# A change to a kernel

A Trainium2 kernel in raw Bass. Each change is traced through the code before it is run; then its result is given, and at the end why.

## The inputs

From the reference program:

~~~python
D_MODEL = 1024
BATCH = 1
SEQ = 1024
DEPTH = 1
DEC_BATCH = 8
DEC_SEQ = 4
PAST_LEN = 4096
PAGE_SIZE = 128
M_HEADS = 4
M_HEAD_DIM = D_MODEL // M_HEADS
M_WIDTH = M_HEADS * M_HEAD_DIM
M_CHUNK = 128
A_HEADS = 16
A_KV_HEADS = 4
A_GROUP = A_HEADS // A_KV_HEADS
A_HEAD_DIM = D_MODEL // A_HEADS
A_Q_WIDTH = A_HEADS * A_HEAD_DIM
A_KV_WIDTH = A_KV_HEADS * A_HEAD_DIM
WINDOW = 128
ROPE_DIM = A_HEAD_DIM // 4
ROPE_THETA = 500000.0
N_GROUPS = 4
EXPERTS_PER_GROUP = 8
N_EXPERTS = N_GROUPS * EXPERTS_PER_GROUP
TOP_K = 2
EXPERT_FF = D_MODEL // 4
MOE_BLOCK = 128
EPS = 1e-6
SPLITS = (M_WIDTH, M_WIDTH, M_WIDTH, M_WIDTH, 2 * M_HEADS, A_Q_WIDTH, A_KV_WIDTH, A_KV_WIDTH, D_MODEL, D_MODEL)
IN_WIDTH = sum(SPLITS)
kernel_name = 'hybrid_mlstm_swa_hmoe_step'
_drawn_inputs = setup_inputs
def setup_inputs(seed: int = 0) -> dict:
    key = jax.random.key(seed)
    ks = jax.random.split(key, 32)
    f32 = jnp.float32
    nrm = lambda k, shape, scale: jax.random.normal(k, shape, f32) * scale
    cache_rows = min(WINDOW, PAST_LEN)
    b_if = jnp.concatenate([
        nrm(ks[8], (DEPTH, M_HEADS), 0.1),
        jnp.broadcast_to(jnp.linspace(3.0, 6.0, M_HEADS, dtype=f32), (DEPTH, M_HEADS)) + nrm(ks[9], (DEPTH, M_HEADS), 0.1),
    ], axis=-1)
    return {
        'x_prompt': nrm(ks[0], (BATCH, SEQ, D_MODEL), 1.0),
        'x_sample': nrm(ks[1], (DEC_BATCH, DEC_SEQ, D_MODEL), 1.0),
        'state_C': nrm(ks[2], (DEPTH, DEC_BATCH, M_HEADS, M_HEAD_DIM, M_HEAD_DIM), 0.05),
        'state_n': nrm(ks[3], (DEPTH, DEC_BATCH, M_HEADS, M_HEAD_DIM), 0.05),
        'state_m': nrm(ks[4], (DEPTH, DEC_BATCH, M_HEADS), 1.0),
        'cache_k': nrm(ks[5], (DEPTH, DEC_BATCH, cache_rows, A_KV_HEADS, A_HEAD_DIM), 1.0),
        'cache_v': nrm(ks[6], (DEPTH, DEC_BATCH, cache_rows, A_KV_HEADS, A_HEAD_DIM), 1.0),
        'w_in': nrm(ks[7], (DEPTH, D_MODEL, IN_WIDTH), D_MODEL ** -0.5),
        'b_if': b_if,
        'norm_mix': 1.0 + nrm(ks[10], (DEPTH, D_MODEL), 0.05),
        'mlstm_norm': 1.0 + nrm(ks[11], (DEPTH, M_WIDTH), 0.05),
        'attn_sinks': nrm(ks[12], (DEPTH, A_HEADS), 0.5),
        'w_proj_a': nrm(ks[13], (DEPTH, M_WIDTH, D_MODEL), M_WIDTH ** -0.5),
        'w_proj_b': nrm(ks[14], (DEPTH, A_Q_WIDTH, D_MODEL), A_Q_WIDTH ** -0.5),
        'w_out': nrm(ks[15], (DEPTH, D_MODEL, D_MODEL), D_MODEL ** -0.5),
        'norm_ffn': 1.0 + nrm(ks[16], (DEPTH, D_MODEL), 0.05),
        'w_group': nrm(ks[17], (DEPTH, D_MODEL, N_GROUPS), D_MODEL ** -0.5),
        'b_group': nrm(ks[18], (DEPTH, N_GROUPS), 0.01),
        'w_router': nrm(ks[19], (DEPTH, D_MODEL, N_EXPERTS), D_MODEL ** -0.5),
        'b_router': nrm(ks[20], (DEPTH, N_EXPERTS), 0.01),
        'w_gate_e': nrm(ks[21], (DEPTH, N_EXPERTS, D_MODEL, EXPERT_FF), D_MODEL ** -0.5),
        'w_up_e': nrm(ks[22], (DEPTH, N_EXPERTS, D_MODEL, EXPERT_FF), D_MODEL ** -0.5),
        'w_down_e': nrm(ks[23], (DEPTH, N_EXPERTS, EXPERT_FF, D_MODEL), EXPERT_FF ** -0.5),
        'norm_final': 1.0 + nrm(ks[24], (D_MODEL,), 0.05),
    }
def setup_inputs(seed=0):
    import zlib
    import numpy as np
    out = dict(_drawn_inputs(seed))
    spreads = {}
    factors = {'attn_sinks': 7.528, 'b_group': 3.593, 'b_router': 3.135}
    for name, (base, spread) in spreads.items():
        noise = np.random.default_rng([zlib.crc32(name.encode()), seed]).standard_normal(out[name].shape)
        drawn = base * np.exp(spread * noise) if base else spread * noise
        out[name] = jnp.asarray(drawn.astype(out[name].dtype))
    for name, factor in factors.items():
        out[name] = (out[name] * factor).astype(out[name].dtype)
    return out
~~~

## The kernel

This version passes the check below. Parts that the changes do not touch are left out, as marked.

~~~python
from contextlib import ExitStack
import numpy as np
import concourse.bass as bass
from concourse import mybir
F32 = mybir.dt.float32
F32R = mybir.dt.float32r
BF16 = mybir.dt.bfloat16
I32 = mybir.dt.int32
U32 = mybir.dt.uint32
ALU = mybir.AluOpType
ACT = mybir.ActivationFunctionType
AX = mybir.AxisListType
D = 1024
KT = D // 128
TP = 1024
NPT = TP // 128
NB, DS = 8, 4
TS = NB * DS
T = TP + TS
NT = NPT + 1
NC = 352
NG = T // NC
MH, MD = 4, 256
AH, AG, AD = 16, 4, 64
WIN = 128
NX = 4
NGRP, EPG, NE, FF = 4, 8, 32, 256
CW = 256
CHUNK = KT * CW
NOVER = (2 * T) // 128
NBLK = NE + NOVER
# ... lines 32 to 47 left out
def rows(t):
    return 128 if t < NPT else TS
def build(nc, x_prompt, x_sample, state_C, state_n, state_m, cache_k, cache_v, w_in, b_if, norm_mix,
# ... lines 51 to 59 left out
    x2_d = nc.dram_tensor("x2_scratch", (T, D), F32, kind="Internal").ap()
# ... lines 61 to 63 left out
    yp = y_prompt[0]
    ys_out = y_sample.rearrange("b t d -> (b t) d")
# ... lines 66 to 73 left out
    with ctx:
        def sem(name):
            return ctx.enter_context(nc.semaphore(name))
        def alloc(stack, name, shape, dt=F32):
            return stack.enter_context(nc.sbuf_tensor(name, shape, dt))
# ... lines 79 to 90 left out
        def C(name, p=128):
            o, w = OFF[name]
            return cst[0:p, o:o + w]
        s1 = ExitStack()
        with s1:
# ... lines 96 to 139 left out
            with sc_:
                nd = alloc(sc_, "nd", [128, NT, MD + 1])
# ... lines 142 to 182 left out
        with s3:
            a3 = lambda n, s, dt=F32: alloc(s3, n, s, dt)
# ... lines 185 to 190 stand in the diff
                mixT = b3("mixT", [128, KT, T])
                sgt = [b3(f"sgt{i}", [128, T]) for i in range(2)]
                tmp3 = b3("tmp3", [128, NC])
        s4 = ExitStack()
        with s4:
# ... lines 196 to 201 left out
            with s4a:
                b4 = lambda n, s, dt=F32: alloc(s4a, n, s, dt)
                x2 = b4("x2", [128, NT, D])
                s4n = ExitStack()
                with s4n:
# ... lines 207 to 214 stand in the diff
                LE = b4("LE", [128, NT, NE])
                m8 = b4("m8", [128, NT, 8])
                i8 = b4("i8", [128, NT, 8], U32)
                v8 = b4("v8", [128, NT, 8])
                j8 = b4("j8", [128, NT, 8], U32)
# ... lines 220 to 225 stand in the diff
                R = b4("R", [128, NT + 1, NE])
                RO = b4("RO", [128, 2, NT, NE])
# ... lines 228 to 234 stand in the diff
                ovf = b4("ovf", [1, 2, NOVER])
# ... lines 236 to 242 stand in the diff
                stg = stage + [c4(f"stg{i}", [128, CHUNK]) for i in range(4)]
                xg = [c4(f"xg{i}", [128, D]) for i in range(2)]
                xh = [c4(f"xh{i}", [128, KT, 128], F32R) for i in range(2)]
                xl = [c4(f"xl{i}", [128, KT, 128], F32R) for i in range(2)]
                ixs = [c4(f"ixs{i}", [128, 1], I32) for i in range(2)]
                dxs = [c4(f"dxs{i}", [128, 1], I32) for i in range(2)]
                sg_ = c4("sg_", [128, FF])
                hh = c4("hh", [128, FF])
# ... lines 251 to 263 stand in the diff
        WL = [w[:, :] for w in wlo] + [fl[:, i * CHUNK:(i + 1) * CHUNK] for i in range(4)]
        pb = [ctx.enter_context(nc.psum_tensor(f"pb{i}", [128, 512], F32)) for i in range(4)]
        pw = ctx.enter_context(nc.psum_tensor("pw", [128, 2, 512], F32))
        pq = ctx.enter_context(nc.psum_tensor("pq", [128, 2, 512], F32))
# ... lines 268 to 275 left out
        ld_x = [sem(f"ld_x{i}") for i in range(NX)]
# ... lines 277 to 346 left out
        ld_n = sem("ld_n")
        f_sg = sem("f_sg")
        f_gn = sem("f_gn")
        f_mu = sem("f_mu")
        f_tr = sem("f_tr")
# ... lines 352 to 354 left out
        q_sg = sem("q_sg")
# ... lines 356 to 358 left out
        mx_lo = sem("mx_lo")
# ... lines 360 to 367 left out
        st_h = [sem(f"st_h{i}") for i in range(2)]
        n_tr = sem("n_tr")
        n_tc = sem("n_tc")
        n_lg = sem("n_lg")
        n_lc = sem("n_lc")
        init_r = sem("init_r")
        r_v = sem("r_v")
# ... lines 375 to 382 stand in the diff
        e_xh = sem("e_xh")
        e_xl = sem("e_xl")
# ... lines 385 to 395 left out
        f_o = sem("f_o")
        st_f = [sem(f"st_f{i}") for i in range(NX)]
# ... lines 398 to 418 left out
        def tok(t):
            return slice(t * 128, t * 128 + rows(t))
# ... lines 421 to 428 left out
        def LX2(t):
            if t < 2:
                return ld_q[0], 16 * KT + 32
            if t < 5:
                return ld_q[1], 16 * KT + 48
# ... lines 434 to 440 stand in the diff
        def _(sp):
# ... lines 442 to 448 left out
            for t in range(NT):
                if t >= NX:
                    sp.wait_ge(x_n, t - NX + 1)
                sp.dma_start(xt[t % NX][0:rows(t), :], xrows(t)).then_inc(ld_x[t % NX], 16)
                if t == 0:
                    sp.dma_start(gB[:, :], norm_mix.to_broadcast([128, D])).then_inc(ld_c, 16)
# ... lines 455 to 490 left out
            sp.dma_start(sinks[:, :], attn_sinks.to_broadcast([128, AH])).then_inc(ld_a, 16)
            def qkv(dst, src, sem_):
# ... lines 493 to 496 left out
                sp.dma_start(dst[:, ZK:ZO], src[:, ZK:ZO]).then_inc(sem_, 16)
            for i in range(4):
                for b in range(2):
                    sp.wait_ge(X_tr, BL(i, b - 2))
                    qkv(X[b], zt_d[tok(2 * i + b), :], ld_X[b])
                    if i == 1 and b == 0:
# ... lines 503 to 507 left out
                        for cache, dst in ((cache_k, kc), (cache_v, vc)):
                            sp.dma_start(dst[:, :, :], cache[0].rearrange("b w g d -> w b (g d)")).then_inc(ld_b, 16)
# ... lines 510 to 524 left out
            sp.dma_start(tng[:, :], mlstm_norm.to_broadcast([128, D])).then_inc(ld_n, 16)
            for n in range(2 * NT):
# ... lines 527 to 529 left out
                if n >= NX:
                    sp.wait_ge(f_tr, n - NX + 1)
                sp.dma_start(tin[n % NX][0:rows(t), :], (hm_d, o_d)[p][tok(t), :]).then_inc(ld_t[n % NX], 16)
# ... lines 533 to 535 left out
                if t == NT - 1:
                    for k in range(KT):
                        r = KT * p + k
                        if r >= 2:
                            sp.wait_ge(q_ev, 3 * (r - 1))
                        sp.dma_start(sgt[r % 2][:, :], zg_d[r * 128:(r + 1) * 128, :]).then_inc(ld_q[r % 2], 16)
# ... lines 542 to 550 stand in the diff
                sp.dma_start(wr[:, :, 0:NGRP], w_group[0].rearrange("(k p) n -> p k n", p=128)).then_inc(ld_r, 16)
                sp.dma_start(wr[:, :, NGRP:NGRP + NE], w_router[0].rearrange("(k p) n -> p k n", p=128)).then_inc(ld_r, 16)
            sp.dma_start(rb[:, 0:NGRP], b_group.to_broadcast([128, NGRP])).then_inc(ld_r, 16)
            sp.dma_start(rb[:, NGRP:NGRP + NE], b_router.to_broadcast([128, NE])).then_inc(ld_r, 16)
# ... lines 555 to 558 left out
            for t in range(NT):
                sp.wait_ge(o_ev, 3 * NT + t + 1)
                sp.dma_start(x2_d[tok(t), :], x2[0:rows(t), t, :]).then_inc(st_x, 16)
# ... lines 562 to 569 left out
            sp.wait_ge(r_v, R_END)
            sp.wait_ge(st_x, 16 * NT)
            for i in range(2):
# ... lines 573 to 582 stand in the diff
                    used_ = sp.value_load(ovt[0:1, 0, bass.ds(j, 1)], min_val=0, max_val=1)
                    e_ = sp.value_load(ovt[0:1, 1, bass.ds(j, 1)], min_val=0, max_val=NE - 1)
                    with sp.If(used_ > 0):
                        expert_weights(e_, 0, j * 3 + (N_MOE + 3 * NE), 3)
                    with sp.Else():
                        sp.nop()
            with sp.Else():
                sp.nop()
# ... lines 591 to 607 stand in the diff
        def _(pe):
            for s in (m_s1, m_qc, m_nu, m_cu, u_cu, w_use, X_tr, a_s, a_pt, a_pv,
# ... lines 610 to 698 left out
            def s3(h, b):
                if b == 0:
                    pe.wait_ge(m_kb, h + 2)
                    pe.wait_ge(m_ce, K(h, NPT - 1))
# ... lines 703 to 707 left out
            def gate_columns():
                pe.wait_ge(gv_r, 1)
                for t in range(NT):
                    if t >= 2:
                        pe.wait_ge(gq_c, t - 1)
                    pe.transpose(AB[t % 2][0:rows(t), 0:128], gq[:, tok(t)], ident).then_inc(gq_t, 1)
                pe.wait_ge(gq_c, NT)
# ... lines 715 to 863 left out
            TB = [[pb[2], pb[3]], [pw[:, 0, :], pw[:, 1, :]]]
            pe.wait_ge(b_v, 2)
            for p in range(2):
                def transposed(t):
# ... lines 868 to 874 left out
                    transpose_tile(tin[n % NX], rows(t), TB[n % 2]).then_inc(f_tr, 1)
# ... lines 876 to 890 left out
            for c in range(4):
                for t in range(NT + 3 if c == 3 else NT):
                    q = NT * c + t
                    if t < NT:
# ... lines 895 to 898 left out
                        if c == 0:
                            pe.wait_ge(mx_lo, t + 1)
# ... lines 901 to 910 left out
                    if c == 3 and t >= 3:
                        u = t - 3
                        if u == 0:
                            pe.wait_ge(ld_r, 80)
                        pe.wait_ge(n_tc, u + 1)
# ... lines 916 to 922 stand in the diff
            pe.wait_ge(n_lc, NT)
            pe.matmul(pq[:, 0, 0:NT * NE], C("ustrict"), A[:, :, :].rearrange("p t e -> p (t e)"),
                      start=True, stop=False)
# ... lines 926 to 932 stand in the diff
            pe.wait_ge(r_v, R_END)
            def transposes_x(e, par, k):
                pe.wait_ge(e_x[par], k * 16 + 16)
# ... lines 936 to 1014 left out
        def _(act):
# ... lines 1016 to 1020 left out
            def copy(out, in_, scale=1.0):
                return act.activation(out, in_, ACT.Copy, scale=scale)
            def split_hi(n, st, sl, lds, back=2):
                act.wait_ge(ld_w[st], lds)
                act.wait_ge(w_use, W(n - back))
                copy(WH[sl], stg[st][:, :]).then_inc(w_hi, 1)
# ... lines 1027 to 1029 left out
            for t in range(NT + 2):
                if t < NT:
                    act.wait_ge(ld_x[t % NX], 16 * (t // NX + 1))
# ... lines 1033 to 1037 left out
                if t >= 2:
                    u = t - 2
                    act.wait_ge(x_t, u + 1)
                    for g in range(2):
                        i_ = copy(aTh[:, 4 * g:4 * g + 4, tok(u)],
                                  XB[u % 3][g].rearrange("p (a b) -> p a b", a=4)[:, :, 0:rows(u)])
                    i_.then_inc(x_hi, 1)
                if t == 2:
                    act.wait_ge(ld_g, 64)
                    copy(wifh[:, :, :], wif[:, :, :]).then_inc(gw_h, 1)
            split_hi(0, 0, 0, lds(0))
            for g in range(NG):
# ... lines 1050 to 1052 left out
                copy(gf[:, gsl], ZB[(g + 1) % 2][32:36, 0:NC]).then_inc(z_ev, 1)
# ... lines 1054 to 1065 left out
            def m_step(h, c):
# ... lines 1067 to 1071 left out
                if c < NT - 1:
                    act.wait_ge(m_cu, K(h, prev(c)))
                    copy(kw[c % 2][:, :], b[:, 256:512], scale=hcol[:, c, 3:4]).then_inc(m_kw, 1)
# ... lines 1075 to 1085 left out
            with act.Fori(0, MH) as h:
                split_hi(h * 4 + 1, 1, 1, lds(1, h, 4))
                for j in range(12):
                    m, ft, n_ = j // 6, j % 6 // 3, j % 3
                    act.wait_ge(z_mm, h * 30 + (G_M + 1 + j))
                    dst = (qT, kT)[m][:, ft, n_ * NC:(n_ + 1) * NC]
                    copy(dst, ZB[j % 2][:, 0:NC], scale=(1.0, MD ** -0.5)[m]).then_inc(z_ev, 1)
# ... lines 1093 to 1100 left out
                for j in range(18):
                    t, n = j % 9, rows(j % 9)
                    act.wait_ge(z_mm, h * 30 + (G_M + 13 + j))
                    if j < 9:
                        copy(v1[0:n, t, 0:MD], ZB[j % 2][0:n, 0:CW]).then_inc(z_ev, 1)
                    else:
                        act.wait_ge(z_st[t % 2], zst_h(h, t))
                        copy(zo[t % 2][0:n, :], ZB[j % 2][0:n, 0:CW]).then_inc(z_ev, 1)
# ... lines 1109 to 1116 left out
                    if j >= 9:
                        square(h, j - 9)
                        act.wait_ge(z_ev, h * 30 + (G_M + 13 + j))
                        act.dma_start(zt_d[tok(t), bass.ds(h * CW, CW)], zo[t % 2][0:n, :]).then_inc(z_st[t % 2], 16)
            with act.Fori(0, 3) as i:
                split_hi(i * 2 + (N_D + 1), 1, 1, lds(N_D + 1, i, 2))
                for j in range(18):
# ... lines 1124 to 1126 left out
                    copy(zo[j % 2][0:n, :], ZB[j % 2][0:n, 0:CW]).then_inc(z_ev, 1)
# ... lines 1128 to 1132 left out
            def filler_out(i, b, f):
                act.wait_ge(z_mm, i * 12 + (G_G + 6 * b + f + 1))
                act.wait_ge(zg_st[f % 2], i * 96 + 16 * (3 * b + f // 2 + 1))
                copy(go[f % 2][:, :], ZB[f % 2][:, 0:NC]).then_inc(z_ev, 1)
# ... lines 1137 to 1139 left out
            def exps(i, b, u):
# ... lines 1141 to 1144 left out
                for e in range(2):
                    h = 2 * u + e
                    i_ = act.activation(Pm[u % 2][:, e, :], Sm[u % 2][:, e, :], ACT.Exp, bias=nmx[:, h:h + 1],
                                        accum_out=den[:, h:h + 1])
                i_.then_inc(a_e, 1)
# ... lines 1150 to 1152 left out
            with act.Fori(0, NPT // 2) as i:
                for b in range(2):
# ... lines 1155 to 1159 left out
                    copy(kTs[b][:, :, :], pw[:, 0, 0:256].rearrange("p (j t) -> p j t", j=2)).then_inc(X_ev, 1)
# ... lines 1161 to 1169 left out
            for k in range(4):
                i_ = copy(kTc[:, :, 2 * k:2 * k + 2, :].rearrange("p g b w -> p b g w"),
                          pb[k][:, :].rearrange("p (b g w) -> p b g w", b=2, g=2))
            i_.then_inc(b_a, 1)
# ... lines 1174 to 1177 left out
            copy(kTn[:, :, :], pw[:, 0, 256:320].rearrange("p (g t) -> p g t", g=2)).then_inc(b_a, 1)
# ... lines 1179 to 1182 left out
            TB = [[pb[2], pb[3]], [pw[:, 0, :], pw[:, 1, :]]]
            for p in range(2):
                split_hi(N_PA + 4 * p + 1, 1, 1, lds(N_PA + 4 * p + 1))
                for t in range(NT + 1):
# ... lines 1187 to 1191 left out
                    if t >= 1:
                        u, k = n - 1, rows(t - 1)
                        act.wait_ge(f_tr, u + 1)
                        if u == NT:
                            act.wait_ge(q_mm, 24)
                        for g in range(2):
                            i_ = copy(aTh[:, 4 * g:4 * g + 4, tok(t - 1)],
                                      TB[u % 2][g].rearrange("p (a b) -> p a b", a=4)[:, :, 0:k]
                                      if u % 2 else TB[0][g][:, :].rearrange("p (a b) -> p a b", a=4)[:, :, 0:k])
                        i_.then_inc(f_hi, 1)
                for r in range(KT * p, KT * (p + 1)):
                    act.wait_ge(ld_q[r % 2], 16 * (r // 2 + 1))
                    act.activation(sgt[r % 2][:, :], sgt[r % 2][:, :], ACT.Sigmoid).then_inc(q_sg, 1)
# ... lines 1205 to 1210 left out
            for t in range(NT):
                copy(aTh[:, :, tok(t)], mixT[:, :, tok(t)]).then_inc(mx_hi, 1)
            for c in range(3):
                split_hi(N_WO + c + 1, (c + 1) % 2, (c + 1) % 2, lds(N_WO + c + 1))
            for t in range(NT + 1):
                if t < NT:
                    n = rows(t)
                    act.wait_ge(o_ev, 3 * NT + t + 1)
                    if t >= 2:
                        act.wait_ge(n_h, t - 1)
                        act.wait_ge(n_tr, t - 1)
                        act.wait_ge(st_h[t % 2], 16 * (t // 2))
                    act.activation(h2[t % 2][0:n, :], x2[0:n, t, :], ACT.Square,
                                   accum_out=ssum[0:n, t:t + 1]).then_inc(n_sq, 1)
# ... lines 1225 to 1235 stand in the diff
                split_hi(N_MOE + m, m, m, lds(N_MOE + m))
            act.wait_ge(r_v, 1)
# ... lines 1238 to 1242 left out
            def split_one(par, k, n, m, back):
# ... lines 1244 to 1246 left out
                copy(WH[s], stg[s][:, :]).then_inc(w_hi, 1)
# ... lines 1248 to 1250 left out
            def x_high(e, par):
                act.wait_ge(e_xt, E(e))
                for g in range(2):
                    i_ = copy(xh[par][:, 4 * g:4 * g + 4, :], TB[0][g][:, :].rearrange("p (a b) -> p a b", a=4))
                i_.then_inc(e_xh, 1)
            def h_high(e):
                act.wait_ge(e_ht, E(e))
                copy(hTh[:, :, :], pb[0][:, 0:256].rearrange("p (a b) -> p a b", a=2)).then_inc(e_hi, 1)
            def y_out(e, par, k):
                act.wait_ge(e_y, E(e))
                act.wait_ge(st_y[par], k * 16 + 16)
                copy(yo[par][:, :].rearrange("p (a n) -> p a n", a=2), pq[:, :, :]).then_inc(e_yc, 1)
# ... lines 1263 to 1272 left out
            act.wait_ge(r_v, R_END)
# ... lines 1274 to 1307 left out
        def _(ve):
# ... lines 1309 to 1313 left out
            def split_lo(n, st, sl):
                ve.wait_ge(w_hi, n + 1)
                ve.tensor_tensor(WL[sl], stg[st][:, :], WH[sl].bitcast(F32), ALU.subtract).then_inc(w_lo, 1)
# ... lines 1317 to 1336 left out
            for t in range(NT + 3):
# ... lines 1338 to 1343 left out
                if t >= 3:
                    u = t - 3
                    ve.wait_ge(x_hi, u + 1)
                    for g in range(2):
                        i_ = ve.tensor_tensor(aTl[:, 4 * g:4 * g + 4, tok(u)],
                                              XB[u % 3][g].rearrange("p (a b) -> p a b", a=4)[:, :, 0:rows(u)],
                                              aTh[:, 4 * g:4 * g + 4, tok(u)].bitcast(F32), ALU.subtract)
                    i_.then_inc(x_lo, 1)
# ... lines 1352 to 1356 left out
            def gates():
# ... lines 1358 to 1397 left out
                ve.tensor_tensor(seq(g2), mpre[:, 1, :].unsqueeze(2).to_broadcast([MH, NB, DS]),
                                 seq(gM), ALU.subtract).then_inc(gv_s, 1)
                ve.tensor_tensor(chk(gf), chk(gi), chk(gM)[:, :, 127:128].to_broadcast([MH, NPT, 128]),
# ... lines 1401 to 1413 stand in the diff
                ve.wait_ge(hp_o, h + 1)
                ve.wait_ge(st_pc, h * 32 + 16)
                ve.tensor_scalar(nmh[:, :], nmrow[:, :], cst[0:MH, bass.ds(h + OFF["ident"][0], 1)], None,
                                 ALU.mult)
                for q in range(4):
                    i_ = ve.tensor_copy(hcol[:, :, q:q + 1], gcol[:, :, bass.ds(h + 32 * q, 1)])
# ... lines 1420 to 1425 left out
                ve.nop().then_inc(h_set, 1)
# ... lines 1427 to 1434 left out
            def numer(h, c):
# ... lines 1436 to 1440 left out
                ve.tensor_tensor(nd[0:n, c, :], pq[0:n, 0, 0:MD + 1], t1[0:n, :], ALU.add).then_inc(m_nd, 1)
# ... lines 1442 to 1471 left out
            with ve.Fori(0, MH) as h:
                split_lo(h * 4 + 1, 1, 1)
                with ve.If(h < 1):
# ... lines 1475 to 1482 stand in the diff
                                          C("bmq").rearrange("p (b t) -> p b t", b=NB), ALU.mult)
                i_.then_inc(m_qm, 1)
                split_lo(h * 4 + 3, 1, 1)
# ... lines 1486 to 1505 left out
            def rope(x, n, cs, sn):
# ... lines 1507 to 1510 left out
                r_ = [rp[0:n, k, :, :] for k in range(4)]
# ... lines 1512 to 1539 left out
            def outputs(i, b, g):
# ... lines 1541 to 1550 left out
                ve.tensor_tensor(ot[b][:, g * 256:(g + 1) * 256].rearrange("p (j d) -> p j d", j=4),
                                 pq[:, g % 2, :].rearrange("p (j d) -> p j d", j=4)[:, :, lo:lo + AD],
                                 rden[:, hs].unsqueeze(2).to_broadcast([128, 4, AD]), ALU.mult).then_inc(a_oe, 1)
# ... lines 1554 to 1593 left out
            for p in range(4):
                ve.tensor_copy(sPT[:, p, 0:2, :], pb[p][:, 0:256].rearrange("p (k t) -> p k t", k=2))
                i_ = ve.tensor_copy(sPT[0:TS, p, 2, :], pb[p][0:TS, 256:384])
            i_.then_inc(b_v, 1)
# ... lines 1598 to 1603 left out
            ve.tensor_tensor(so[:, :, :], pq[:, 0, 0:256].rearrange("p (k d) -> p k d", k=4),
                             rden[:, 0:4].unsqueeze(2).to_broadcast([128, 4, AD]), ALU.mult).then_inc(b_v, 1)
            TB = [[pb[2], pb[3]], [pw[:, 0, :], pw[:, 1, :]]]
            def gated(t):
                k, x = rows(t), tin[t % NX]
                ve.wait_ge(f_gn, t + 1)
                ve.wait_ge(f_sg, t + 1)
                ve.tensor_tensor(x[0:k, :], x[0:k, :], tmo[t % NX][0:k, :], ALU.mult).then_inc(f_mu, 1)
            for p in range(2):
                split_lo(N_PA + 4 * p + 1, 1, 1)
                for t in range(NT + 1):
# ... lines 1615 to 1617 left out
                    if t >= 1:
                        u, k = n - 1, rows(t - 1)
                        ve.wait_ge(f_hi, u + 1)
                        for g in range(2):
                            bank = TB[u % 2][g] if u % 2 else TB[0][g][:, :]
                            i_ = ve.tensor_tensor(aTl[:, 4 * g:4 * g + 4, tok(t - 1)],
                                                  bank.rearrange("p (a b) -> p a b", a=4)[:, :, 0:k],
                                                  aTh[:, 4 * g:4 * g + 4, tok(t - 1)].bitcast(F32), ALU.subtract)
                        i_.then_inc(f_lo, 1)
                for c in range(4):
                    for f in range(6):
# ... lines 1629 to 1631 left out
                        ve.wait_ge(q_sg, r + 1)
# ... lines 1633 to 1640 left out
                        if f == 1 and c > 0:
                            n = N_PA + 4 * p + c + 1
                            split_lo(n, n % 2, n % 2)
            for t in range(NT):
                ve.wait_ge(mx_hi, t + 1)
                ve.tensor_tensor(aTl[:, :, tok(t)], mixT[:, :, tok(t)], aTh[:, :, tok(t)].bitcast(F32), ALU.subtract
# ... lines 1647 to 1652 stand in the diff
            def logits(t):
                n = rows(t)
                ve.wait_ge(n_lg, t + 1)
                ve.tensor_tensor(LG[0:n, t, 0:NGRP], pq[0:n, t % 2, 0:NGRP], rb[0:n, 0:NGRP], ALU.add)
# ... lines 1657 to 1682 left out
            def bc(a, shape, *at):
                for k in at:
                    a = a.unsqueeze(k)
                return a.to_broadcast(shape)
            gidx, w2, dv, xv_, pg, nm = (r1[:, k, :] for k in range(6))
            io = C("iota")
# ... lines 1689 to 1712 left out
            ve.tensor_tensor(dv, v8[:, :, 1], v8[:, :, 0], ALU.subtract).then_inc(r_v, 1)
# ... lines 1714 to 1717 left out
            for k in range(2):
                ve.tensor_tensor(O[:, k, :, :], bc(io[:, 0:NE], [128, NT, NE], 1), bc(ee[:, k, :], [128, NT, NE], 2),
                                 ALU.is_equal)
            ve.drain()
            for k in range(2):
                ve.tensor_tensor(O[:, k, :, :], O[:, k, :, :], bc(C("valid"), [128, NT, NE], 2), ALU.mult)
# ... lines 1724 to 1735 stand in the diff
            ve.tensor_scalar(w2, xv_, 1.0, None, ALU.add)
            ve.drain()
# ... lines 1738 to 1741 left out
            ve.tensor_tensor(wgt[:, 1, :], wgt[:, 0, :], xv_, ALU.mult)
            ve.wait_ge(r_p, 1)
# ... lines 1744 to 1749 stand in the diff
            ov, incl, base, seen = (cnt[:, k, :] for k in range(4))
            ve.tensor_reduce(ov, cmp8[:, :, :], AX.X, ALU.add)
            slv = lambda k: sl[:, k, :]
            r_, b_, q_, rr, blk, t0, mq, place = (slv(k) for k in range(8))
# ... lines 1754 to 1761 left out
            ve.tensor_tensor(seen, seen, R[:, NT, :], ALU.subtract)
            ve.tensor_reduce(q_, cmpq[:, :, :], AX.X, ALU.add)
# ... lines 1764 to 1770 stand in the diff
            ve.tensor_tensor(RO[:, :, :, :], O[:, :, :, :], seen.unsqueeze(1).unsqueeze(1).to_broadcast(
                [128, 2, NT, NE]), ALU.mult)
            e_ = ee[:, :, :].rearrange("p k t -> p (k t)")
            ve.scalar_tensor_tensor(out=t0, in0=b_, scalar=float(NE - 1), in1=q_, op0=ALU.add, op1=ALU.add)
# ... lines 1775 to 1778 left out
            ve.tensor_tensor(t0, t0, mq, ALU.mult)
            ve.drain()
# ... lines 1781 to 1803 stand in the diff
                             ALU.is_le)
            ve.tensor_scalar(ovf[:, 0, :], io[0:1, 0:NOVER], incl[0:1, NE - 1:NE], None, ALU.is_lt)
# ... lines 1806 to 1820 left out
            ve.nop().then_inc(r_v, 1)
# ... lines 1822 to 1830 left out
            def x_low(e, par):
                ve.wait_ge(e_xh, E(e))
                for g in range(2):
                    i_ = ve.tensor_tensor(xl[par][:, 4 * g:4 * g + 4, :],
                                          TB[0][g][:, :].rearrange("p (a b) -> p a b", a=4),
                                          xh[par][:, 4 * g:4 * g + 4, :].bitcast(F32), ALU.subtract)
                i_.then_inc(e_xl, 1)
# ... lines 1838 to 1861 left out
            with ve.If(any_ > 0):
                with ve.Fori(0, NOVER) as j:
# ... lines 1864 to 1870 left out
                    with ve.Else():
                        ve.nop()
# ... lines 1873 to 1879 stand in the diff
                    ve.wait_ge(ld_x[t % NX], LXF(t))
                    ve.wait_ge(f_y[t % NX], 32 * (t // NX + 1))
                    for k, y in enumerate((y1, y2)):
                        i_ = ve.scalar_tensor_tensor(out=x[0:n, :], in0=y[t % NX][0:n, :],
# ... lines 1884 to 1886 left out
                            ve.drain()
                    i_.then_inc(f_a, 1)
# ... lines 1889 to 1894 stand in the diff
                    ve.wait_ge(n_sq, NT + t + 1)
                    ve.tensor_scalar(msq[0:rows(t), t:t + 1], ssum[0:rows(t), t:t + 1], 1.0 / D, EPS,
                                     ALU.mult, ALU.add).then_inc(n_ms, 1)
        @block.gpsimd
        def _(gp):
# ... lines 1900 to 1915 left out
            with gp.Fori(0, MH) as h:
                gp.wait_ge(m_ce, K(h, NPT - 1))
# ... lines 1918 to 1936 left out
                gp.dma_start(hm_d[0:TP, bass.ds(h * MD, MD)].rearrange("(t p) e -> p t e", p=128),
                             nd[:, 0:NPT, 0:MD]).then_inc(st_hm, 16)
                gp.dma_start(hm_d[TP:T, bass.ds(h * MD, MD)], nd[0:TS, NPT, 0:MD]).then_inc(st_hm, 16)
# ... lines 1940 to 1950 left out
            def times_norm(t):
                gp.wait_ge(ld_t[t % NX], LDT(t))
                x = tin[t % NX][0:rows(t), :]
                gp.tensor_tensor(x, x, tng[0:rows(t), :], ALU.mult).then_inc(f_gn, 1)
            gp.wait_ge(ld_n, 16)
# ... lines 1956 to 1963 left out
            for t in range(NT + 1):
# ... lines 1965 to 1969 left out
                if t >= 1:
# ... lines 1971 to 1976 stand in the diff
                gp.wait_ge(e_xt, E(e - 2))
                gp.tensor_copy(ixs[par][:, :], column(0, e)
                               ).then_inc(e_ix, 1)
                gp.wait_ge(e_ix, e + 1)
                gp.sem_inc(carry[2], 1)
                gp.indirect_dma_start(out=xg[par][:, :], out_offset=None, in_=h2_d,
                                      in_offset=bass.IndirectOffsetOnAxis(ap=ixs[par][:, 0:1], axis=0),
                                      bounds_check=T - 1, oob_is_err=False).then_inc(e_x[par], 16)
# ... lines 1985 to 1992 left out
            gp.wait_ge(r_v, R_END)
# ... lines 1994 to 2004 stand in the diff
                store_y(2 * i, 0)
                gather(2 * i + 4, 0)
# ... lines 2007 to 2102 left out
~~~

## The check

Each version is built for the chip and then run in the instruction-level simulator with its race detector on. The run must end, and the outputs must be finite and agree with the reference within bounds. A version can fail by a data race, a semaphore race, a deadlock, NaN or inf, wrong values, a read of memory that it has not written, or a refusal by the build. The simulator fills memory that was never written with NaN and refuses most reads of bytes that still belong to an earlier tile.

## Change 1, to the kernel above

~~~diff
--- before.py
+++ after.py
@@ -185,6 +185,7 @@
             s3b = ExitStack()
             with s3b:
                 b3 = lambda n, s, dt=F32: alloc(s3b, n, s, dt)
+                b3("pad3", [128, 2 * NBLK + 4 * NT + 2 * NOVER + 32])
                 tng = b3("tng", [128, D])
                 tt = [b3(f"tt{i}", [128, D]) for i in range(2 * NX)]
                 tin, tmo = tt[0::2], tt[1::2]
@@ -207,8 +208,10 @@
                     gF = alloc(s4n, "gF", [128, D])
                     h2 = [alloc(s4n, f"h2{i}", [128, D]) for i in range(2)]
                 OR = b4("OR", [128, 2 * NT, 128])
-                b4("rest", [128, 3 * D - 2 * NT * 128])
-                h2T = b4("h2T", [128, KT, 128])
+                emp = b4("emp", [128, 2, NBLK])
+                cmp8 = b4("cmp8", [128, NE, 8])
+                b4("rest", [128, 3 * D - 2 * NT * 128 - 2 * NBLK - 8 * NE])
+                h2T = [b4(f"h2T{i}", [128, KT, 128]) for i in range(2)]
                 wr = b4("wr", [128, KT, 128])
                 rb = b4("rb", [128, 36])
                 LG = b4("LG", [128, NT, 8])
@@ -220,6 +223,9 @@
                 r1 = b4("r1", [128, 16, NT])
                 gmk = b4("gmk", [128, NT, NGRP])
                 ee = b4("ee", [128, 2, NT])
+                smk = b4("smk", [128, NE, NT])
+                Ae = b4("Ae", [128, NE, NT])
+                cum = b4("cum", [128, NE, NT])
                 O = b4("O", [128, 2, NT, NE])
                 A = b4("A", [128, NT, NE])
                 Ac = b4("Ac", [128, NT + 1, NE])
@@ -228,7 +234,6 @@
                 onesf = b4("onesf", [128, 128])
                 cnt = b4("cnt", [128, 4, NE])
                 thr = b4("thr", [128, 8])
-                cmp8 = b4("cmp8", [128, NE, 8])
                 cmpq = b4("cmpq", [128, 2 * NT, 8])
                 ge = b4("ge", [128, NT, NGRP])
                 sl = b4("sl", [128, 8, 2 * NT])
@@ -236,7 +241,6 @@
                 cmp = b4("cmp", [1, NOVER, NE])
                 OB = b4("OB", [128, 2 * NT, 2, NBLK])
                 big = b4("big", [128, 1])
-                emp = b4("emp", [128, 2, NBLK])
             s4b = ExitStack()
             with s4b:
                 c4 = lambda n, s, dt=F32: alloc(s4b, n, s, dt)
@@ -251,13 +255,13 @@
                 hTh = c4("hTh", [128, 2, 128], F32R)
                 hTl = c4("hTl", [128, 2, 128], F32R)
                 yo = [c4(f"yo{i}", [128, D]) for i in range(2)]
+                xr = [c4(f"xr{i}", [128, D]) for i in range(NX)]
             s4c = ExitStack()
             with s4c:
                 d4 = lambda n, s, dt=F32: alloc(s4c, n, s, dt)
-                xr = [d4(f"xr{i}", [128, D]) for i in range(NX)]
+                gE = d4("gE", [128, D])
                 y1 = [d4(f"y1{i}", [128, D]) for i in range(NX)]
                 y2 = [d4(f"y2{i}", [128, D]) for i in range(NX)]
-                gE = d4("gE", [128, D])
         fh = aTh[:, :, :].rearrange("p k t -> p (k t)")
         fl = aTl[:, :, :].rearrange("p k t -> p (k t)")
         WH = [w[:, :] for w in whi] + [fh[:, i * CHUNK:(i + 1) * CHUNK] for i in range(4)]
@@ -375,8 +379,8 @@
         r_a = sem("r_a")
         r_p = sem("r_p")
         st_x = sem("st_x")
+        e_ix = sem("e_ix")
         m_end = sem("m_end")
-        e_ix = sem("e_ix")
         e_dx = sem("e_dx")
         e_x = [sem(f"e_x{i}") for i in range(2)]
         e_xt = sem("e_xt")
@@ -434,7 +438,7 @@
             return ld_x2, 16 * (NT - 5)
         def E(e):
             return e + (1 + AHEAD)
-        R_END = 4
+        R_END = 5
         def LW(par, k, m):
             return k * 16 + (16 + (16 * (N_MOE // 2) if 3 * par + m < 2 else 0))
         @block.sync
@@ -542,9 +546,11 @@
                         if k % 2 == 1:
                             c = k // 2 + 2
                             weights(N_PA + 4 * p + c, cols(proj[p + c // 4], (c % 4) * CW))
-            sp.wait_ge(mx_lo, NT)
+            sp.wait_ge(f_tr, 2 * NT)
+            sp.wait_ge(q_sg, 2 * KT)
             for t in range(NT):
                 sp.dma_start(x2[0:rows(t), t, :], xrows(t)).then_inc(LX2(t)[0], 16)
+            sp.wait_ge(mx_lo, NT)
             sp.dma_start(gF[:, :], norm_ffn.to_broadcast([128, D])).then_inc(ld_r, 16)
             sp.wait_ge(init_r, 1)
             with nc.allow_non_contiguous_dma(reason="36 columns"):
@@ -573,10 +579,17 @@
                 sp.wait_ge(st_h[i], 16 * ((NT + 1 - i) // 2))
             sp.wait_ge(w_lo, W(N_MOE - 1))
             expert_weights(0, 0, N_MOE, 3, ms=[2])
+            sp.wait_ge(e_x[0], 16)
             with sp.Fori(0, NE // 2 - 1) as i:
                 expert_weights(2 * i + 1, 1, i * 6 + (N_MOE + 3), 6)
                 expert_weights(2 * i + 2, 0, i * 6 + (N_MOE + 6), 6)
             expert_weights(NE - 1, 1, N_MOE + 3 * (NE - 1), 6)
+            def x_again(t):
+                if t >= NX:
+                    sp.wait_ge(st_f[t % NX], 16 * (t // NX))
+                sp.dma_start(xr[t % NX][0:rows(t), :], x2_d[tok(t), :]).then_inc(ld_x[t % NX], 16)
+            for t in range(NX):
+                x_again(t)
             any_ = sp.value_load(ovt[0:1, 0, 0:1], min_val=0, max_val=1)
             with sp.If(any_ > 0):
                 with sp.Fori(0, NOVER) as j:
@@ -591,17 +604,12 @@
                 sp.nop()
             sp.wait_ge(m_end, 1)
             sp.dma_start(gE[:, :], norm_final.unsqueeze(0).to_broadcast([128, D])).then_inc(ld_n, 16)
-            for t in range(-NX, NT):
-                if t >= 0:
-                    sp.wait_ge(f_o, t + 1)
-                    dst = yp[tok(t), :] if t < NPT else ys_out
-                    sp.dma_start(dst, xr[t % NX][0:rows(t), :]).then_inc(st_f[t % NX], 16)
-                u = t + NX
-                if u < NX or (t >= 1 and u - 1 < NT):
-                    u = u if u < NX else u - 1
-                    if u >= NX:
-                        sp.wait_ge(st_f[u % NX], 16 * (u // NX))
-                    sp.dma_start(xr[u % NX][0:rows(u), :], x2_d[tok(u), :]).then_inc(ld_x[u % NX], 16)
+            for t in range(NT):
+                sp.wait_ge(f_o, t + 1)
+                dst = yp[tok(t), :] if t < NPT else ys_out
+                sp.dma_start(dst, xr[t % NX][0:rows(t), :]).then_inc(st_f[t % NX], 16)
+                if 1 <= t <= NT - NX:
+                    x_again(t + NX - 1)
             for i in range(NX):
                 sp.wait_ge(st_f[i], 16 * ((NT - 1 - i) // NX + 1))
         @block.tensor
@@ -916,7 +924,7 @@
                         if u >= 2:
                             pe.wait_ge(n_lc, u - 1)
                         for k in range(KT):
-                            mm = pe.matmul(pq[0:rows(u), u % 2, 0:128], h2T[:, k, 0:rows(u)], wr[:, k, :],
+                            mm = pe.matmul(pq[0:rows(u), u % 2, 0:128], h2T[u % 2][:, k, 0:rows(u)], wr[:, k, :],
                                            start=(k == 0), stop=(k == KT - 1))
                         mm.then_inc(n_lg, 1)
             pe.wait_ge(r_v, 2)
@@ -926,7 +934,8 @@
             pe.matmul(pq[:, 0, 0:NT * NE], onesf[:, :], Ac[:, 0:NT, :].rearrange("p t e -> p (t e)"),
                       start=False, stop=True)
             pe.matmul(pq[:, 1, 0:NE], onesf[:, :], Ac[:, NT, :], start=True, stop=True).then_inc(r_p, 1)
-            pe.wait_ge(r_v, 3)
+            pe.wait_ge(r_v, 4)
+            pe.wait_ge(f_gn, NT + 1)
             for a in range(2 * NT):
                 mm = pe.matmul(pw[:, 0, 0:2 * NBLK], OR[:, a, :], OB[:, a, :, :].rearrange("p k b -> p (k b)"), start=(a == 0), stop=(a == 2 * NT - 1))
             mm.then_inc(r_p, 1)
@@ -1225,11 +1234,11 @@
                 if t >= 1:
                     u = t - 1
                     act.wait_ge(n_tr, u + 1)
-                    if u >= 1:
-                        act.wait_ge(n_lg, u)
+                    if u >= 2:
+                        act.wait_ge(n_lg, u - 1)
                     for g in range(2):
                         bank = TB[u % 2][g] if u % 2 else TB[0][g][:, :]
-                        i_ = copy(h2T[:, 4 * g:4 * g + 4, 0:rows(u)],
+                        i_ = copy(h2T[u % 2][:, 4 * g:4 * g + 4, 0:rows(u)],
                                   bank.rearrange("p (a b) -> p a b", a=4)[:, :, 0:rows(u)])
                     i_.then_inc(n_tc, 1)
             for m in range(2):
@@ -1401,13 +1410,14 @@
                                  ALU.subtract)
                 ve.tensor_tensor(seq(gf), seq(gi), seq(gM)[:, :, DS - 1:DS].to_broadcast([MH, NB, DS]),
                                  ALU.subtract).then_inc(gv_s, 1)
+            def gate_columns():
                 ve.wait_ge(gi_r, 3)
                 ve.nop().then_inc(gv_r, 1)
                 for t in range(NT):
                     ve.wait_ge(gq_t, t + 1)
                     ve.tensor_copy(gcol[0:rows(t), t, :], AB[t % 2][0:rows(t), 0:128]).then_inc(gq_c, 1)
                 ve.drain()
-                ve.memset(nd[:, :, :], 0.0)
+                ve.memset(nd[:, NT - 1, :], 0.0)
                 ve.drain()
             def head_set(h):
                 ve.wait_ge(m_t1, M(h, -1))
@@ -1475,8 +1485,12 @@
                     gates()
                 with ve.Else():
                     ve.nop()
+                split_lo(h * 4 + 2, 0, 0)
+                with ve.If(h < 1):
+                    gate_columns()
+                with ve.Else():
+                    ve.nop()
                 head_set(h)
-                split_lo(h * 4 + 2, 0, 0)
                 ve.wait_ge(z_ev, h * 30 + (G_M + 12))
                 for d in range(2):
                     i_ = ve.tensor_tensor(qTm[:, d, :, :], qT[:, d, TP:T].unsqueeze(1).to_broadcast([128, NB, TS]),
@@ -1647,6 +1661,8 @@
                                  ).then_inc(mx_lo, 1)
             ve.wait_ge(mx_lo, NT)
             ve.memset(wr[:, :, :], 0.0).then_inc(init_r, 1)
+            ve.memset(smk[:, :, 1:NT], 1.0)
+            ve.memset(smk[:, :, 0:1], 0.0)
             ve.memset(LG[:, :, :], -3e38)
             ve.memset(LE[:, :, :], 0.0)
             ve.memset(onesf[:, :], 1.0)
@@ -1724,12 +1740,13 @@
             ve.memset(Ac[:, 0, :], 0.0)
             ve.drain()
             ve.tensor_tensor(A[:, :, :], O[:, 0, :, :], O[:, 1, :, :], ALU.add)
-            ve.drain()
-            for t in range(NT):
-                i_ = ve.tensor_tensor(Ac[:, t + 1, :], Ac[:, t, :], A[:, t, :], ALU.add)
-                if t < NT - 1:
-                    ve.drain()
-            i_.then_inc(r_v, 1)
+            ve.tensor_tensor(Ae[:, :, :], O[:, 0, :, :].rearrange("p t e -> p e t"),
+                             O[:, 1, :, :].rearrange("p t e -> p e t"), ALU.add)
+            ve.drain()
+            flat = lambda a: a[:, :, :].rearrange("p e t -> p (e t)")
+            ve.tensor_tensor_scan(flat(cum), flat(smk), flat(Ae), 0.0, ALU.mult, ALU.add)
+            ve.drain()
+            ve.tensor_copy(Ac[:, 1:NT + 1, :], cum[:, :, :].rearrange("p e t -> p t e")).then_inc(r_v, 1)
             ve.tensor_scalar(thr[:, :], io[:, 0:8], 128.0, 128.0, ALU.mult, ALU.add)
             ve.wait_ge(r_a, 1)
             ve.tensor_reduce(pg, ge[:, :, :], AX.X, ALU.add)
@@ -1744,6 +1761,8 @@
             ve.tensor_copy(R[:, 0:NT, :], pq[:, 0, 0:NT * NE].rearrange("p (t e) -> p t e", t=NT))
             ve.tensor_copy(R[:, NT, :], pq[:, 1, 0:NE])
             ve.drain()
+            for k in range(2):
+                ve.wait_ge(st_h[k], 16 * ((NT + 1 - k) // 2))
             ve.tensor_tensor(cmp8[:, :, :], bc(R[:, NT, :], [128, NE, 8], 2), bc(thr[:, :], [128, NE, 8], 1), ALU.is_gt)
             ve.tensor_tensor(RO[:, :, :, :], O[:, :, :, :], bc(R[:, 0:NT, :], [128, 2, NT, NE], 1), ALU.mult)
             ve.drain()
@@ -1764,7 +1783,8 @@
             ve.drain()
             ve.tensor_tensor(RO[:, :, :, :], O[:, :, :, :], base.unsqueeze(1).unsqueeze(1).to_broadcast(
                 [128, 2, NT, NE]), ALU.mult)
-            ve.scalar_tensor_tensor(out=rr, in0=q_, scalar=-128.0, in1=r_, op0=ALU.mult, op1=ALU.add)
+            ve.scalar_tensor_tensor(out=rr, in0=q_, scalar=-128.0, in1=r_, op0=ALU.mult, op1=ALU.add
+                                    ).then_inc(r_v, 1)
             ve.drain()
             ve.tensor_reduce(b_, ro, AX.X, ALU.add)
             ve.drain()
@@ -1781,23 +1801,20 @@
             ve.tensor_tensor(blk, t0, e_, ALU.add)
             ve.drain()
             ve.tensor_reduce(place, ro, AX.X, ALU.add)
-            for k in range(2):
-                ve.wait_ge(st_h[k], 16 * ((NT + 1 - k) // 2))
-            ve.tensor_tensor(OR[:, :, :], bc(io, [128, 2 * NT, 128], 1), bc(rr, [128, 2 * NT, 128], 2), ALU.is_equal)
-            for k in range(2):
-                ve.tensor_tensor(OB[:, :, k, :], bc(io[:, 0:NBLK], [128, 2 * NT, NBLK], 1),
-                                 bc(blk, [128, 2 * NT, NBLK], 2), ALU.is_equal)
+            ve.tensor_tensor(OB[:, :, 0, :], bc(io[:, 0:NBLK], [128, 2 * NT, NBLK], 1),
+                             bc(blk, [128, 2 * NT, NBLK], 2), ALU.is_equal)
             ve.drain()
             ve.tensor_tensor(place, place, r_, ALU.add)
             ve.drain()
             ve.scalar_tensor_tensor(out=t0.rearrange("p (k t) -> p k t", k=2), in0=place.rearrange(
                 "p (k t) -> p k t", k=2), scalar=1.0, in1=bc(C("valid"), [128, 2, NT], 1), op0=ALU.add, op1=ALU.mult)
+            ve.drain()
+            ve.tensor_tensor(OB[:, :, 1, :], OB[:, :, 0, :], bc(t0, [128, 2 * NT, NBLK], 2), ALU.mult)
+            ve.drain()
             ob = OB[:, :, 0, :].rearrange("p (k t) b -> p k t b", k=2)
             for k in range(2):
-                ve.tensor_tensor(ob[:, k], ob[:, k], bc(C("tokid"), [128, NT, NBLK], 2), ALU.mult)
-            ve.drain()
-            ve.tensor_tensor(OB[:, :, 1, :], OB[:, :, 1, :], bc(t0, [128, 2 * NT, NBLK], 2), ALU.mult
-                             ).then_inc(r_v, 1)
+                i_ = ve.tensor_tensor(ob[:, k], ob[:, k], bc(C("tokid"), [128, NT, NBLK], 2), ALU.mult)
+            i_.then_inc(r_v, 1)
             ve.tensor_copy(slot[:, :, :].rearrange("p k t -> p (k t)"), place)
             ve.tensor_scalar(big[:, :], C("tokid")[:, 0:1], float(2 ** 17), None, ALU.add)
             ve.tensor_tensor(cmp[:, :, :], bc(incl[0:1], [1, NOVER, NE], 1), bc(io[0:1, 0:NOVER], [1, NOVER, NE], 2),
@@ -1873,7 +1890,6 @@
             with ve.Else():
                 ve.nop()
                 ve.nop()
-            ve.wait_ge(ld_n, 32)
             for t in range(NT + 1):
                 if t < NT:
                     n, x = rows(t), xr[t % NX]
@@ -1889,6 +1905,8 @@
                 if t >= 1:
                     u, n, x = t - 1, rows(t - 1), xr[(t - 1) % NX]
                     ve.wait_ge(n_rs, NT + u + 1)
+                    if u == 0:
+                        ve.wait_ge(ld_n, 32)
                     ve.scalar_tensor_tensor(out=x[0:n, :], in0=x[0:n, :], scalar=rstd[0:n, u:u + 1],
                                             in1=gE[0:n, :], op0=ALU.mult, op1=ALU.mult).then_inc(f_o, 1)
                 if t < NT:
@@ -1971,6 +1989,12 @@
                     u = t - 1
                     gp.wait_ge(n_h, u + 1)
                     gp.dma_start(h2_d[tok(u), :], h2[u % 2][0:rows(u), :]).then_inc(st_h[u % 2], 16)
+            gp.wait_ge(r_v, 3)
+            for k in range(2):
+                gp.wait_ge(st_h[k], 16 * ((NT + 1 - k) // 2))
+            gp.tensor_tensor(OR[:, :, :], C("iota").unsqueeze(1).to_broadcast([128, 2 * NT, 128]),
+                             sl[:, 3, :].unsqueeze(2).to_broadcast([128, 2 * NT, 128]), ALU.is_equal
+                             ).then_inc(f_gn, 1)
             def column(k, e):
                 return idx[:, k, e:e + 1] if isinstance(e, int) else idx[:, k, bass.ds(e, 1)]
             def gather(e, par):
@@ -1994,11 +2018,10 @@
             gp.wait_ge(st_x, 16 * NT)
             for i in range(2):
                 gp.wait_ge(st_h[i], 16 * ((NT + 1 - i) // 2))
-            for x in xg:
-                gp.memset(x[:, :], 0.0)
-            gp.drain()
-            gather(0, 0)
-            gather(1, 1)
+            for e in range(2):
+                gp.memset(xg[e][:, :], 0.0)
+                gp.drain()
+                gather(e, e)
             gather(2, 0)
             with gp.Fori(0, NE // 2 - 2) as i:
                 gather(2 * i + 3, 1)
~~~

### Trace

1. Hunks in order.
 - `pad3` is added at the head of s3b; it moves tng, tt, mixT, sgt, tmp3.
 - `emp` and `cmp8` move up beside OR, over the gF/h2 region; `h2T` becomes two buffers.
 - `smk`, `Ae`, `cum` are added; the old `cmp8` and `emp` places go.
 - `xr` moves from s4c to s4b; `gE` goes first in s4c.
 - The `e_ix` declaration moves; `R_END` goes 4 to 5.
 - sp: x2 loads wait on `f_tr` 2*NT and `q_sg` 2*KT, and `mx_lo` NT comes after them.
 - sp: wait `e_x[0]` 16; `x_again` for 0..3 before the overflow part; the final loop is rewritten.
 - pe: `h2T[u % 2]`; waits `r_v` 4 and `f_gn` NT+1.
 - act: the `n_lg` wait is relaxed.
 - ve: `gate_columns` is split from `gates`; nd memset is narrowed; split_lo moves.
 - ve: smk memsets, scan, st_h waits moved, new r_v increment, OB rebuilt, ld_n wait moved.
 - gp: OR is built on gpsimd with an `f_gn` increment; xg memset and gathers are interleaved.

2. Sizes. NT=9, NOVER=2112//128=16, NBLK=48. OR is 2304 floats per partition. `emp` takes 96, `cmp8` 256, and `rest` = 3072-2304-96-256 = 416, positive. The sum stays 3072 floats, which equals gF plus two h2.
 `pad3` = 96+36+32+32 = 196 floats. The growth after h2T is 1024 (h2T) + 3*288 = 864, minus 352 for the removed cmp8/emp, so 1536 floats or 6 KiB. s4b gains xr, 4*1024 floats = 16 KiB. The allocation total cannot be formed because stage, cst and other parts are left out.

3. Does the x2 load start too early? x2 (9*1024 floats) is at the start of s4a. It may overlie s3b's pad3, tng, tt[0..7] and then mixT. pad3+tng+tt = 196+1024+8192 = 9412 floats, against x2's 9216. If s4a and s3b start at related offsets, x2 ends inside tt and never reaches mixT, which explains the pad: lines 196-201 shift it by fixed amounts. The formula 2*NBLK+4*NT+2*NOVER+32 resembles s4-level buffers: idx-like [128,2,NBLK]=96, slot and wgt [2,NT] each, together 36, ovt 2*NOVER=32, and 32 more. So x2 starts below 196 and ends below 9412, before mixT's start. The sizes fit. Last uses of tng/tt: tng read by gp `times_norm` before `f_gn`, which precedes `f_mu`, then the transpose with `f_tr`. `f_tr` 2*NT = 18 covers both passes, because transposes run one per n over 2*NT.

4. Does tmo have a reader beyond `f_tr`? `gated` reads tmo and then increments f_mu, which the transpose awaits. `q_sg` 2*KT = 16 covers sigmoid on sgt, and act order places tmo's sigmoids before it. The sgt loads are issued by sp itself. That closes it.
 LX2 semaphores: `ld_q[0]` counts 16*KT then x2 loads. ld_q[0] gets 8 sgt loads = 128 = 16*KT, and t<2 adds 32. Act waits `ld_q[r%2] >= 16*(r//2+1)`, last 128. Could x2's increments on ld_q meet an sgt wait early? ve readers of sgt wait on q_sg. That closes it; this is what the q_sg wait is for. `ld_x2` is fresh.

5. gF over h2's neighbourhood is loaded after `mx_lo` NT, and it lies beyond x2 over mixT; mixT's last readers are the act copy (before mx_lo) and ve mx_lo. smk, written by ve after `ve.wait_ge(mx_lo, NT)`, lies further on, over mixT/sgt/tmp3 or beyond. sgt and tmp3 have ve as last reader, and act's sigmoid precedes. The pre-existing memsets of LG share that guard.

6. `h2T` pair: the act copy for u writes `h2T[u%2]`. Its last reader is matmul u-2, whose `n_lg` reaches u-1. For u=2 the wait is n_lg>=1; for u=8 it is 7. u=0 and 1 are new buffers over mixT, read last before mx_lo; act began this after o_ev > 3*NT. pe waits `n_tc` u+1. Wait `n_lc` u-1 guards the pq halves. Closed.

7. `gate_columns` on ve. pe runs its own `gate_columns`, waiting `gv_r` 1, and its placement is left out; the printed pe code already defines it as a function. ve now does split_lo(h*4+2) first, which needs `w_hi` h*4+3. Act's split_hi of that load is in lines 1093-1100, not shown, after some j of the copies; it does not need head_set. If pe's gate_columns comes earlier than the matmuls which feed that split_hi, pe waits on gv_r, issued only after split_lo(2), which needs act's split_hi(2), which waits `w_use` W(0) and perhaps some z_ev. W(0) is the use of the m=0 weights, in j 0..5 or so. The pe call position is hidden. Its def stands after s3 and before the M loop, with the call unseen. The kernel file is the old one where pe's call is fixed and unchanged; before, ve did gates including columns, then head_set, then split_lo(2). If pe's call sits before work for chunk 2, the order is fine when it follows group 1 or weight 0. The call most naturally sits within the h loop, under If(h<1), after the q and k matmuls. The AB banks it uses cannot be traced. No printed line settles it.
 split_lo(2) before head_set: WL[0] must be free. Its act split_hi waits `w_use` W(0), so old use is complete. That closes it.

8. nd memset narrowed to `nd[:, NT-1, :]`. nd tiles 0..7 are written in full by `numer` with n=128 for t<8, columns 0..MD inclusive: `nd[0:n, c, :]` from pq 0:MD+1. Tile 8 has only 32 rows written, so its other rows need the memset. It is covered. The memset comes before the first numer on the same engine, with drains.

9. Scan. Ae is [e,t]; smk is 0 at t=0 and 1 elsewhere. state = smk*state + Ae, so cum[e,t] is the inclusive prefix per expert. Ac[t+1] = cum[.,t]; Ac[0]=0. Equal to the old loop. The flat views are contiguous, each 288 elements. The smk memsets write disjoint columns and were followed by later drains. Ae reads O, written with a drain before. A and Ae are both complete at the drain. The copy increments r_v, becoming 2, and pe reads A and Ac. A finished before the drain. Ac[:,0] was memset before a drain. All closed. PE reads smk nowhere.

10. r_v counts: 1 (dv), 2 (Ac), 3 (rr), 4 (OB), 5 (final nop). Act waits `r_v` 1; R_END=5. pe waits 4 before OB reading. gp waits 3 for sl[:,3,:], which is rr, index 3 in the unpack r_,b_,q_,rr. Correct. Does the old r_v 3 have another waiter among the printed lines? Only pe. Then `r_p` increments: 1 after counts, 2 after the placement matmul.

11. OR on gpsimd: SBUF inputs iota and sl, output SBUF, F32; legal. Existing waits: st_h 16*5 and 16*4 for the h2 region; gF's readers are earlier than n_h, and h2's act/pe accesses end before n_lg. h2 tile reads by pe transpose precede n_tr and so n_lc and r_v 2. `f_gn`: 18 in times_norm? `gp.tensor_tensor(...).then_inc(f_gn, 1)` is waited by `gated(t)`: `f_gn >= t+1`, and only for p=0 (hm), since t is 0..8. So f_gn ends at 9 = NT, and NT+1 = 10 is right. OR readers: pe only. During OR, does ve write sl? ve writes b_, t0, mq, place, blk, none of them rr. The data is ordered by the wait.

12. cmp8 now lies over the h2/gF space: `emp` and `cmp8` follow OR at 2304..2656, inside h2's second buffer. ve's cmp8 write waits for st_h first. ve, pe and act accesses to h2 are complete because r_p 1 follows n_lc NT. The old place of the waits had OR after; now they precede cmp8. `emp` is written later on ve. s4b is a sibling stack after s4a: does c4 memory overlay s4a? stg and xg lie over x2 or OR. Stage weights for par 0, ms=[2], already wait for st_x and r_v R_END. OR, OB are last read by pe before r_p 2, which ve waits for before final r_v 5.

13. OB: k=0 is is_equal with blk, after drain. OB[1] = OB[0]*t0, t0 drained; then a drain, then OB[0] *= tokid. Old OB[1] = is_equal*t0: same. t0 was used in forming blk earlier and is overwritten as before. Increment r_v on the second tokid op; OB[1] was drained. The k=0 half of the loop precedes without drain, but ve is a strict FIFO and writes complete ahead; the same pattern increments on the last of a pair elsewhere in the kernel.

14. xr in s4b and `x_again`. Loads into xr[0..3] are issued after the last expert_weights but before overflow experts finish. xr is its own space beside yo, so no expert buffer is overlaid. What of s4a readers under it? xr comes late in s4b; it may overlie OB, emp, big, slot. sp has passed r_v 5. Does ve, act or pe touch s4a names after r_v 5? `big` and `emp` precede it. `ld_x[t%NX]` from x_again: LXF counts unchanged, per slot order 0,4,8. Is ld_x in use by anything during experts? No printed line shows so.

15. Final loop. For t=1..5, x_again(t+3)=4..8, waiting `st_f[t'%4]` 16*(t'//4). At t=1: u=4, wait st_f[0]>=16, the store of t=0 issued. At t=5: u=8, wait st_f[0]>=32, the store of 4 issued. NT-NX=5. All nine are loaded. gE, y1, y2 in s4c: gE is loaded after m_end, at the base of s4c, where y1 used to follow xr. If s4c starts at s4b's base, gE 1024, y1, y2 cover 9216 floats, over stg (4*2048=8192), then xg (2048): 10240. So xr is beyond. m_end covers experts. y1/y2 gathers by gp are guarded in lines 2007-2102, left out, with the xg/yo ends covered by the former wait.

16. ld_n: norm load and gE, 32. `ld_n` wait moves to u==0 in the final multiply, before its first gE read. Closed. gE has no other reader.

17. sp `wait_ge(e_x[0], 16)` before the Fori. Gather(0,0) sets e_x[0] to 16, but gather(2,0) takes it to 32 on the same semaphore. gather(2) waits `e_xt >= E(0)`, so it follows transposes of 0, and pe had waited e_x 16. Does sp's wait race with gather(2)'s increments? At 16 the wait is met by gather(0) alone, since gather 2 starts only after 16 has arrived. No deadlock: gather(0) waits E(-2), which is pre-set; sp has already issued the m=2 weights of expert 0.

18. gp memset of xg[1] now runs while gather(0,0) is in flight; different buffers. `gather` waits e_ix e+1. In gather(0), `e_xt` E(-2) = -2+1+AHEAD holds by initial increments. Fine.

19. Scan operands: `flat(smk)`, `flat(Ae)` both SBUF on partitions 0, so the quadrant starts are equal. smk's memset at 0:1 and 1:NT precede LG memsets; ordering is closed by drains later.

20. Weighing. The arithmetic, counts and region ends agree. The remaining risks are the hidden pe position of `gate_columns` and the 16 KiB growth of s4b. The riskiest new access is the early x2 load over tt, closed by `sp.wait_ge(f_tr, 2 * NT)` with a pad that keeps x2's end before mixT. The forecast is a pass.

Verdict before the run: it passes the check (chance of passing: 77 in 100).

### Result

The version was refused by the build.

~~~text
AssertionError: tensor_tensor on nc.gpsimd: is_equal with in0 dt.float32, in1 dt.float32 and out dt.float32 has no Pool-engine datapath: with a floating-point out the Pool engine runs only pow, or add, subtract and mult on floating-point inputs (neuron-cc: NCC_IBIR766 "the Pool engine only supports pow/add/subtract/mult for float TensorTensor", or NCC_IXCG966 / NCC_IXCG083 when in0 is a 32- or 64-bit integer); use nc.vector.tensor_tensor
  line 2123, in kernel: build(nc, *args)
  line 1916, in build: @block.gpsimd
  line 1995, in _: gp.tensor_tensor(OR[:, :, :], C("iota").unsqueeze(1).to_broadcast([128, 2 * NT, 128]),
~~~

## Trying a fix

The build stops at line 1995, in the `@block.gpsimd` body of line 1916, before anything runs. The change moved the building of `OR` to `gp.tensor_tensor(OR[:, :, :], ..., ALU.is_equal)`. `C("iota")`, `sl[:, 3, :]` and `OR` are float32, and for a `tensor_tensor` with a floating-point output the Pool engine runs only pow, or add, subtract and mult on floating-point inputs. Step 11 of the trace called this legal. As a `tensor_tensor`, the compare has to run on the vector engine, as the message says. The place before `OB` serves: `rr` is drained there, `st_h` was awaited before `cmp8`, and `r_v` 4 follows for the reader. Without the gpsimd increment `f_gn` ends at NT, so the wait of `pe` for NT + 1 must go too. The other printed Pool `tensor_tensor`, in `times_norm`, is a mult.

~~~diff
--- before.py
+++ after.py
@@ -936,5 +936,4 @@
             pe.matmul(pq[:, 1, 0:NE], onesf[:, :], Ac[:, NT, :], start=True, stop=True).then_inc(r_p, 1)
             pe.wait_ge(r_v, 4)
-            pe.wait_ge(f_gn, NT + 1)
             for a in range(2 * NT):
                 mm = pe.matmul(pw[:, 0, 0:2 * NBLK], OR[:, a, :], OB[:, a, :, :].rearrange("p k b -> p (k b)"), start=(a == 0), stop=(a == 2 * NT - 1))
@@ -1802,4 +1801,5 @@
             ve.drain()
             ve.tensor_reduce(place, ro, AX.X, ALU.add)
+            ve.tensor_tensor(OR[:, :, :], bc(io, [128, 2 * NT, 128], 1), bc(rr, [128, 2 * NT, 128], 2), ALU.is_equal)
             ve.tensor_tensor(OB[:, :, 0, :], bc(io[:, 0:NBLK], [128, 2 * NT, NBLK], 1),
                              bc(blk, [128, 2 * NT, NBLK], 2), ALU.is_equal)
@@ -1990,10 +1990,4 @@
                     gp.wait_ge(n_h, u + 1)
                     gp.dma_start(h2_d[tok(u), :], h2[u % 2][0:rows(u), :]).then_inc(st_h[u % 2], 16)
-            gp.wait_ge(r_v, 3)
-            for k in range(2):
-                gp.wait_ge(st_h[k], 16 * ((NT + 1 - k) // 2))
-            gp.tensor_tensor(OR[:, :, :], C("iota").unsqueeze(1).to_broadcast([128, 2 * NT, 128]),
-                             sl[:, 3, :].unsqueeze(2).to_broadcast([128, 2 * NT, 128]), ALU.is_equal
-                             ).then_inc(f_gn, 1)
             def column(k, e):
                 return idx[:, k, e:e + 1] if isinstance(e, int) else idx[:, k, bass.ds(e, 1)]
~~~

The refused instruction is gone and the same compare stands on `ve`, where the kernel had it before. Drains stand between `OR` and the fourth `r_v` increment, which `pe` awaits. The increment at `rr` stays, so `R_END` remains 5. No space is added. The remaining risk is a fault that the refusal hid: the left-out `gate_columns` call on `pe`, the early x2 loads against the pad, or the SBUF total. These weigh more than the patch. Chance of passing: 72 in 100.

The patched version passed the check.

The run confirms that the refused compare was the only thing the check objected to: change 1 passes with `OR` built on `ve`. The patched version was not run on a chip. The patch cures the fault and gives up one part of the change, the chance that the Pool engine builds `OR` while `ve` forms `OB`. The `r_v` increment on `rr` no longer has a printed waiter of its own. That `f_gn` ends at NT rests partly on left-out calls of `times_norm`.

## Why change 1 failed

The deciding rule comes from the message: which operations a float32 `tensor_tensor` may use depends on the engine, and a comparison is not among those of the Pool engine. Before the change the compare stood on `ve`, behind that queue's own `st_h` waits and the drain after `rr`. `OB` and the `r_v` increment that `pe` awaits followed it in the same queue, so the building of `OR` needed no wait on a Pool compute instruction.

On a chip. The build refuses this version, so no program exists and nothing reaches a chip.

The trace in hindsight. Step 11 went wrong. It says "OR on gpsimd: SBUF inputs iota and sl, output SBUF, F32; legal", which checks memory and dtype but not the pair of operation and engine. The one other Pool `tensor_tensor` that is printed, in `times_norm`, uses `ALU.mult`, while every printed comparison of the kernel before the change runs on `ve`. Moving an operation across engines should have raised the question there.

Step 7 left the order of `gate_columns` open, and the patched version passed with that split in place.

To carry over. When a change moves a `tensor_tensor` with a floating-point output to `nc.gpsimd`, check its ALU operation against what the Pool engine accepts there (pow, or add, subtract and mult on floating-point inputs) as well as its memory and dtype; a comparison such as `is_equal` with such an output is refused.
